# A change to a kernel

A Trainium2 kernel in Tile. Each change is traced through the code before it is run; then its result is given, and at the end why.

## The inputs

From the reference program:

~~~python
D_MODEL = 2048
BATCH = 1
SEQ = 256
DEPTH = 2
GRID_W = 64
HEAD_DIM = 128
N_MIX_HEADS = 12
N_KV_HEADS = 4
N_MEM_HEADS = 4
N_MEM = 256
NA_WIN_H = 8
NA_WIN_W = 16
Q_BLOCK = 128
D_FF = 4 * D_MODEL
ROPE_THETA = 10000.0
EPS = 1e-6
N_MIXERS = 2
N_A_LAYERS = (DEPTH + 1) // N_MIXERS
N_B_LAYERS = DEPTH // N_MIXERS
MIX_WIDTH = N_MIX_HEADS * HEAD_DIM
KV_WIDTH = N_KV_HEADS * HEAD_DIM
MEM_WIDTH = N_MEM_HEADS * HEAD_DIM
A_IN_WIDTH = 3 * MIX_WIDTH + MEM_WIDTH
B_IN_WIDTH = MIX_WIDTH + 2 * KV_WIDTH + MEM_WIDTH
CAT_WIDTH = MIX_WIDTH + MEM_WIDTH
kernel_name = "hybrid_natten_axialgqa_encoder"
_drawn_inputs = setup_inputs
def setup_inputs(seed: int = 0) -> dict:
    key = jax.random.key(seed)
    ks = jax.random.split(key, 16)
    f32 = jnp.float32
    def dense(k, shape, fan_in):
        return jax.random.normal(k, shape, f32) * (fan_in ** -0.5)
    def gain(k, shape):
        return 1.0 + 0.02 * jax.random.normal(k, shape, f32)
    return {
        "x": jax.random.normal(ks[0], (BATCH, SEQ, D_MODEL), f32),
        "mem": jax.random.normal(ks[1], (BATCH, N_MEM, D_MODEL), f32),
        "mem_norm": gain(ks[2], (D_MODEL,)),
        "attn_norm": gain(ks[3], (DEPTH, D_MODEL)),
        "mlp_norm": gain(ks[4], (DEPTH, D_MODEL)),
        "a_w_in": dense(ks[5], (N_A_LAYERS, D_MODEL, A_IN_WIDTH), D_MODEL),
        "a_rpb": 0.1 * jax.random.normal(ks[6], (N_A_LAYERS, N_MIX_HEADS, 2 * NA_WIN_H - 1, 2 * NA_WIN_W - 1), f32),
        "b_w_in": dense(ks[7], (N_B_LAYERS, D_MODEL, B_IN_WIDTH), D_MODEL),
        "b_q_norm": gain(ks[8], (N_B_LAYERS, HEAD_DIM)),
        "b_k_norm": gain(ks[9], (N_B_LAYERS, HEAD_DIM)),
        "w_mem_kv": dense(ks[10], (DEPTH, D_MODEL, 2 * MEM_WIDTH), D_MODEL),
        "w_o": dense(ks[11], (DEPTH, CAT_WIDTH, D_MODEL), CAT_WIDTH),
        "w_up": dense(ks[12], (DEPTH, D_MODEL, D_FF), D_MODEL),
        "w_down": dense(ks[13], (DEPTH, D_FF, D_MODEL), D_FF),
        "final_norm": gain(ks[14], (D_MODEL,)),
    }
def setup_inputs(seed=0):
    import zlib
    import numpy as np
    out = dict(_drawn_inputs(seed))
    spreads = {}
    factors = {'mem_norm': 8.0,
     'attn_norm': 7.34,
     'a_rpb': 3.061,
     'b_q_norm': 8.0,
     'b_k_norm': 8.0,
     'final_norm': 2.789}
    for name, (base, spread) in spreads.items():
        noise = np.random.default_rng([zlib.crc32(name.encode()), seed]).standard_normal(out[name].shape)
        drawn = base * np.exp(spread * noise) if base else spread * noise
        out[name] = __import__('jax').numpy.asarray(drawn.astype(out[name].dtype))
    for name, factor in factors.items():
        out[name] = (out[name] * factor).astype(out[name].dtype)
    return out
~~~

## The kernel

This version passes the check below. Lines that stand in the diff are not repeated here, as marked.

~~~python
import math
from contextlib import ExitStack
import numpy as np
import concourse.bass as bass
import concourse.tile as tile
from concourse import mybir
from concourse._compat import with_exitstack
F32 = mybir.dt.float32
F32R = mybir.dt.float32r
AF = mybir.ActivationFunctionType
ALU = mybir.AluOpType
AX = mybir.AxisListType
P = 128
D = 2048
SEQ = 256
NT = SEQ // P
KT = D // P
DFF = 8192
HD = 128
NH = 12
NKV = 4
NMH = 4
GRID_W = 64
WIN_H, WIN_W = 8, 16
ROWS = SEQ // GRID_W
THETA = 10000.0
EPS = 1e-6
SCALE = HD**-0.5
CH = 2048
HALF = CH // 2
# ... lines 31 to 42 stand in the diff
    def __init__(self, kind, src, acts, first, last, start, done):
        self.kind, self.src, self.acts = kind, src, acts
        self.first, self.last, self.start, self.done = first, last, start, done
@with_exitstack
def encoder_kernel(ctx: ExitStack, tc: tile.TileContext, t: dict, out: bass.AP):
    nc = tc.nc
    const = ctx.enter_context(tc.tile_pool(name="const", bufs=1))
    wpool = ctx.enter_context(tc.tile_pool(name="wpool", bufs=1))
    big = ctx.enter_context(tc.tile_pool(name="big", bufs=2))
    keep = ctx.enter_context(tc.tile_pool(name="keep", bufs=1))
    work = ctx.enter_context(tc.tile_pool(name="work", bufs=2))
# ... lines 54 to 76 stand in the diff
    pending: list = []
    LOOK = 3
    def prep_to(n):
        while state["prep"] < min(n, 2 * len(plan)):
            i = state["prep"]
# ... lines 82 to 94 stand in the diff
        pending.append((state["tick"] + n, fn, args))
    def tick():
        state["tick"] += 1
        while True:
            due = [x for x in pending if x[0] <= state["tick"]]
            if not due:
# ... lines 101 to 139 stand in the diff
        plan.append(Work("S", src, acts, 0, True, start, done))
    def add_m(srcs, acts, done):
        box = {}
        for c, src in enumerate(srcs):
            def start(w, c=c):
                if c == 0:
                    box["ps"] = [ps_acc.tile([P, 512], F32, tag="acc", name="ps_m") for _ in range(NT)]
                w.ps = box["ps"]
            plan.append(Work("M", src, acts, c * 4, c == len(srcs) - 1, start, done))
    def split(dst_hi, dst_lo, src):
        nc.scalar.activation(dst_hi, src, AF.Copy)
        nc.vector.tensor_tensor(dst_lo, src, dst_hi.bitcast(F32), op=ALU.subtract)
    def rstd_of(ss, n, name):
        w = ss.shape[-1]
        v = small.tile([P, w], F32, tag="rs_v", name=f"{name}_v")
        nc.vector.tensor_scalar(v, ss, 1.0 / n, EPS, op0=ALU.mult, op1=ALU.add)
        r = small.tile([P, w], F32, tag="rs_r", name=f"{name}_r")
        nc.gpsimd.tensor_tensor(r, v, mhalf[:, :w], op=ALU.pow)
        return r
    def transposed(dst, srcs, ks, which):
        for a in range(0, len(ks), 2):
            pt = ps_att.tile([P, 2, SEQ], F32, tag="att", name="pt_n")
            for b, k in enumerate(ks[a : a + 2]):
# ... lines 163 to 184 stand in the diff
        s = work.tile([P, SEQ], F32, tag="sum_s", name=f"{name}_s")
        nc.vector.tensor_tensor(s, ps[:, :SEQ], a, op=ALU.add)
        return s
    def attend(qT, kT, v, head, cat, bias=None, gap=1):
# ... lines 189 to 195 stand in the diff
        if bias is not None:
            over = bass.AP(tensor=bias.tensor, offset=bias.offset,
                           ap=[bias.ap[0], [2 * GRID_W, NT], [1, SEQ]])
            nc.vector.scalar_tensor_tensor(sc, sc_ps, SCALE, over, op0=ALU.mult, op1=ALU.add)
            nc.vector.tensor_reduce(nm, sc, axis=AX.X, op=ALU.max, negate=True)
            src, scale = sc, 1.0
        else:
            mx = small.tile([P, NT], F32, tag="mx", name="mx")
            nc.vector.tensor_reduce(mx, sc_ps, axis=AX.X, op=ALU.max)
            nc.vector.tensor_scalar(nm, mx, -SCALE, None, op0=ALU.mult)
            src, scale = sc_ps, SCALE
        for s in range(NT):
            nc.scalar.activation(sc[:, s, :], src[:, s, :], AF.Exp, bias=nm[:, s : s + 1], scale=scale,
                                 accum_out=sm[:, s : s + 1])
        rs = small.tile([P, NT], F32, tag="rs", name="rs")
        nc.vector.reciprocal(rs, sm)
        for s in range(NT):
            nc.vector.tensor_scalar(sc[:, s, :], sc[:, s, :], rs[:, s : s + 1], None, op0=ALU.mult)
        later(gap, attend2, sc, v, head, cat, gap)
    def attend2(sc, v, head, cat, gap):
        pt = ps_att.tile([P, NT, SEQ], F32, tag="att", name="pt_a")
        for s in range(NT):
# ... lines 218 to 294 stand in the diff
        for hd in range(g * GH, (g + 1) * GH):
            add_s(t["w_aq"][hd], get("nT"), a_q_done(hd))
# ... lines 297 to 304 stand in the diff
        s = small.tile([P, NT], F32, tag="ss0", name="ss_t")
        nc.vector.tensor_reduce(s, ssq[which], axis=AX.X, op=ALU.add)
        return s
    def o_done(layer, nb):
        def f(w):
            which = 2 * layer
            for i in range(NT):
                hs = h[:, i, nb * 512 : (nb + 1) * 512]
                nc.vector.tensor_tensor(hs, w.ps[i], hs, op=ALU.add)
                sum_squares(which, i, nb)
            if nb == 0:
                box["hT"] = big.tile([P, KT, 512], F32R, tag="big", name=f"hT{layer}")
            later(1, transposed, box["hT"], [h[:, i, :] for i in range(NT)],
                  list(range(nb * 4, nb * 4 + 4)), (G_M0, G_M1)[layer])
            if nb == 3:
                def inv():
                    v = small.tile([P, NT], F32, tag="rs_v", name="mlp_v")
                    nc.vector.tensor_scalar(v, total(which), 1.0 / D, EPS, op0=ALU.mult, op1=ALU.add)
                    box["inv"] = keep.tile([P, NT], F32, tag="inv", name="inv")
                    nc.vector.reciprocal(box["inv"], v)
                later(2, inv)
        return f
    def up_done(layer, part, m):
        def f(w):
            if m == 0 and part == 0:
                box["h1"] = big.tile([P, KT, 512], F32R, tag="big", name=f"h1_{layer}")
            h1 = box["h1"]
            s = summed(w.ps, "up")
# ... lines 333 to 339 stand in the diff
                hs = h[:, i, nb * 512 : (nb + 1) * 512]
                nc.vector.scalar_tensor_tensor(hs, w.ps[i], box["inv"][:, i : i + 1], hs,
                                               op0=ALU.mult, op1=ALU.add)
# ... lines 343 to 359 stand in the diff
        for part in range(PARTS):
            for m in range(KT):
# ... lines 362 to 383 stand in the diff
            for b in range(2):
# ... lines 385 to 393 stand in the diff
            nc.scalar.activation(y.rearrange("p a b -> p (a b)"), w.ps[i], AF.Copy, scale=box["rstd"][:, i : i + 1])
            y2 = work.tile([P, 4, HD], F32, tag="b_y2", name="b_y2")
            nc.scalar.activation(y2, y, AF.Square)
            ss = small.tile([P, 4], F32, tag="b_ss", name="b_ss")
            nc.vector.tensor_reduce(ss, y2, axis=AX.X, op=ALU.add)
            r = rstd_of(ss, HD, "b_r")
            nc.vector.tensor_tensor(y, y, r[:, :, None].to_broadcast([P, 4, HD]), op=ALU.mult)
            o = work.tile([P, 4, HD], F32, tag="b_o", bufs=3, name="b_o")
            nc.vector.tensor_tensor(o, y, cg[:, i, None, :].to_broadcast([P, 4, HD]), op=ALU.mult)
            yv = y.rearrange("p h (a b c) -> p h a b c", a=2, b=2)
            y2v = y2.rearrange("p h (a b c) -> p h a b c", a=2, b=2)
            sv = sg[:, i, :].rearrange("p (a b c) -> p a b c", a=2, b=2)
            for a in range(2):
                for b in range(2):
                    nc.vector.tensor_tensor(y2v[:, :, a, b, :], yv[:, :, a, 1 - b, :],
                                            sv[:, None, a, b, :].to_broadcast([P, 4, 32]), op=ALU.mult)
            nc.vector.tensor_tensor(o, o, y2, op=ALU.add)
# ... lines 411 to 436 stand in the diff
        for i in range(NT):
# ... lines 438 to 467 stand in the diff
def m_chunks(w):
# ... lines 469 to 474 stand in the diff
    nh = rpb.shape[0]
    cols = np.arange(GRID_W)
    c0 = np.clip(cols - WIN_W // 2, 0, GRID_W - WIN_W)
    inside = (cols[None, :] >= c0[:, None]) & (cols[None, :] < c0[:, None] + WIN_W)
    dc = np.clip(cols[None, :] - cols[:, None] + WIN_W - 1, 0, 2 * WIN_W - 2)
    res = np.full((nh, 2, GRID_W, BJ, GRID_W), MASKED, np.float32)
    for r in range(2):
        for j in range(BJ):
            dr = j + ROWS + 1 - r
            res[:, r, :, j, :] = np.where(inside[None], rpb[:, dr][:, dc], np.float32(MASKED))
    return res.reshape(nh, P, BJ * GRID_W)
def rope_angles():
    tok = np.arange(SEQ)
    half = HD // 2
    inv = np.power(np.float32(THETA), -np.arange(0, half, 2, dtype=np.float32) / np.float32(half)).astype(np.float32)
    row = (tok // GRID_W).astype(np.float32)[:, None] * inv
    col = (tok % GRID_W).astype(np.float32)[:, None] * inv
    ang = np.concatenate([row, row, col, col], axis=1)
    sign = np.repeat(np.array([-1, 1, -1, 1], np.float32), half // 2)
    return np.cos(ang).astype(np.float32), (np.sin(ang) * sign).astype(np.float32)
def kernel(**inputs):
    import concourse.bacc as _bacc
    from concourse.bass_utils import run_bass_kernel_spmd as _run
    a = {k: np.asarray(v) for k, v in inputs.items()}
    a_in, b_in = a["a_w_in"][0], a["b_w_in"][0]
    mix, memw = NH * HD, NMH * HD
    cos, sin = rope_angles()
    def by_tile(x):
# ... lines 503 to 516 stand in the diff
        "w_aq": s_chunks(a_in[:, :mix]),
        "w_ak": s_chunks(a_in[:, mix : 2 * mix]),
        "w_av": m_chunks(a_in[:, 2 * mix : 3 * mix]),
        "w_aqm": s_chunks(a_in[:, 3 * mix :]),
        "w_b": m_chunks(b_in),
    }
    for i in range(2):
        arrays[f"w_km{i}"] = s_chunks(a["w_mem_kv"][i][:, :memw])
        arrays[f"w_vm{i}"] = m_chunks(a["w_mem_kv"][i][:, memw:])
        arrays[f"w_o{i}"] = m_chunks(a["w_o"][i])
        arrays[f"w_up{i}"] = s_chunks(a["w_up"][i])
        arrays[f"w_down{i}"] = m_chunks(a["w_down"][i])
    nc = _bacc.Bacc("TRN2", target_bir_lowering=False, num_devices=1)
    t = {
        n: nc.dram_tensor(f"in_{n}", v.shape, mybir.dt.from_np(v.dtype), kind="ExternalInput").ap()
        for n, v in arrays.items()
    }
    out = nc.dram_tensor("out_0", (SEQ, D), F32, kind="ExternalOutput").ap()
    with tile.TileContext(nc) as tc:
        encoder_kernel(tc, t, out)
    r = _run(nc, [{f"in_{n}": v for n, v in arrays.items()}], core_ids=[0])
    return r.results[0]["out_0"].reshape(1, SEQ, D)
~~~

## The check

Each version is built for the chip and then run in the instruction-level simulator with its race detector on. The run must end, and the outputs must be finite and agree with the reference within bounds. A version can fail by a data race, a semaphore race, a deadlock, NaN or inf, wrong values, a read of memory that it has not written, or a refusal by the build. The simulator fills memory that was never written with NaN and refuses most reads of bytes that still belong to an earlier tile. Tile gives a tile its slot at its first write; tiles of one tag take their slots in the order in which the code first writes them, while other ready work may be reordered; a deadlock over slots is found when the kernel is built.

## Change 1, to the kernel above

~~~diff
--- before.py
+++ after.py
@@ -31,12 +31,12 @@
 PARTS = 4
 MASKED = -1e30
 C_ID = 0
-C_G = C_ID + P
-C_COS = C_G + 5 * KT
+C_COS = C_ID + P
 C_SIN = C_COS + NT * HD
 C_QN = C_SIN + NT * HD
 C_KN = C_QN + HD
 C_END = C_KN + HD
+XW = KT * SEQ
 G_MEM, G_A0, G_A1, G_M0, G_M1 = range(5)
 BJ = ROWS + 2
 class Work:
@@ -54,23 +54,20 @@
     small = ctx.enter_context(tc.tile_pool(name="small", bufs=4))
     ps_acc = ctx.enter_context(tc.tile_pool(name="ps_acc", bufs=4, space=bass.MemoryType.PSUM))
     ps_att = ctx.enter_context(tc.tile_pool(name="ps_att", bufs=4, space=bass.MemoryType.PSUM))
-    mem_raw = []
-    for i in range(NT):
-        m = wpool.tile([P, CH], F32, tag="raw", bufs=3, name=f"mem{i}")
-        nc.sync.dma_start(m, t["mem"][i * P : (i + 1) * P, :])
-        mem_raw.append(m)
+    gains = const.tile([P, 5 * KT], F32, name="gains")
+    nc.scalar.dma_start(gains, t["gains"])
+    h = keep.tile([P, NT, D], F32, name="h")
+    mem0 = h.rearrange("p a b -> p (a b)")
+    for j in range(8):
+        nc.scalar.dma_start(mem0[:, j * 512 : (j + 1) * 512], t["memT"][:, j * 512 : (j + 1) * 512])
     cst = const.tile([P, C_END], F32, name="cst")
-    nc.scalar.dma_start(cst, t["cst"])
-    h = keep.tile([P, NT, D], F32, name="h")
-    for i in range(NT):
-        nc.scalar.dma_start(h[:, i, :], t["x"][i * P : (i + 1) * P, :])
     ident = cst[:, C_ID : C_ID + P]
+    ones = const.tile([P, P], F32, name="ones")
+    nc.gpsimd.memset(ones, 1.0)
     mhalf = const.tile([P, 8], F32, name="mhalf")
-    nc.vector.memset(mhalf, -0.5)
-    sq = const.tile([P, 512], F32, name="sq")
+    nc.gpsimd.memset(mhalf, -0.5)
     def gain(which, k):
-        c = C_G + which * KT + k
-        return cst[:, c : c + 1]
+        return gains[:, which * KT + k : which * KT + k + 1]
     plan: list[Work] = []
     halves = []
     state = {"prep": 0, "tick": 0}
@@ -82,13 +79,18 @@
             c, hf = divmod(i, 2)
             if hf == 0:
                 raw = wpool.tile([P, CH], F32, tag="raw", bufs=3, name=f"raw{c}")
-                nc.sync.dma_start(raw, plan[c].src)
+                step = 512 if c == 0 else CH
+                for a in range(0, CH, step):
+                    nc.sync.dma_start(raw[:, a : a + step], plan[c].src[:, a : a + step])
                 state["raw"] = raw
             r = state["raw"][:, hf * HALF : (hf + 1) * HALF]
             hi = wpool.tile([P, HALF], F32R, tag="hi", bufs=4, name=f"hi{i}")
-            nc.scalar.activation(hi, r, AF.Copy)
             lo = wpool.tile([P, HALF], F32R, tag="lo", bufs=4, name=f"lo{i}")
-            nc.vector.tensor_tensor(lo, r, hi.bitcast(F32), op=ALU.subtract)
+            step = 512 if c == 0 else HALF
+            for a in range(0, HALF, step):
+                nc.scalar.activation(hi[:, a : a + step], r[:, a : a + step], AF.Copy)
+                nc.vector.tensor_tensor(lo[:, a : a + step], r[:, a : a + step],
+                                        hi[:, a : a + step].bitcast(F32), op=ALU.subtract)
             halves.append((hi, lo))
             state["prep"] += 1
     def later(n, fn, *args):
@@ -101,39 +103,50 @@
                 return
             pending.remove(due[0])
             due[0][1](*due[0][2])
+    def m_products(w, hf, i, hi, lo):
+        acts = w.acts()
+        for j in range(2):
+            k = w.first + hf * 2 + j
+            s = slice(j * 512, (j + 1) * 512)
+            ah = acts[:, k, i * P : (i + 1) * P]
+            al = acts[:, k, SEQ + i * P : SEQ + (i + 1) * P]
+            nc.tensor.matmul(w.ps[i], ah, hi[:, s], start=k == 0, stop=False)
+            nc.tensor.matmul(w.ps[i], ah, lo[:, s], start=False, stop=False)
+            nc.tensor.matmul(w.ps[i], al, hi[:, s], start=False, stop=k == KT - 1)
+    def s_products(w, hf, hi, lo):
+        acts, ps = w.acts(), w.ps
+        for j in range(KT // 2):
+            k = hf * (KT // 2) + j
+            s = slice(j * P, (j + 1) * P)
+            nc.tensor.matmul(ps, hi[:, s], acts[:, k, :], start=k == 0, stop=False)
+            nc.tensor.matmul(ps[:, SEQ:], lo[:, s], acts[:, k, :SEQ], start=False, stop=k == KT - 1)
     def run_plan():
         n = 0
-        for c, w in enumerate(plan):
+        for w in plan[:-2]:
             if w.start is not None:
                 w.start(w)
-            acts = w.acts()
             for hf in range(2):
                 prep_to(n + LOOK)
                 hi, lo = halves[n]
                 halves[n] = None
                 if w.kind == "S":
-                    ps = w.ps
-                    for j in range(KT // 2):
-                        k = hf * (KT // 2) + j
-                        s = slice(j * P, (j + 1) * P)
-                        nc.tensor.matmul(ps, hi[:, s], acts[:, k, :], start=k == 0, stop=False)
-                        nc.tensor.matmul(ps[:, SEQ:], lo[:, s], acts[:, k, :SEQ],
-                                         start=False, stop=k == KT - 1)
+                    s_products(w, hf, hi, lo)
                 else:
-                    for j in range(2):
-                        k = w.first + hf * 2 + j
-                        s = slice(j * 512, (j + 1) * 512)
-                        st, sp = k == 0, k == KT - 1
-                        for i in range(NT):
-                            ah = acts[:, k, i * P : (i + 1) * P]
-                            al = acts[:, k, SEQ + i * P : SEQ + (i + 1) * P]
-                            nc.tensor.matmul(w.ps[i], ah, hi[:, s], start=st, stop=False)
-                            nc.tensor.matmul(w.ps[i], ah, lo[:, s], start=False, stop=False)
-                            nc.tensor.matmul(w.ps[i], al, hi[:, s], start=False, stop=sp)
+                    for i in range(NT):
+                        m_products(w, hf, i, hi, lo)
                 n += 1
                 if hf == 1 and w.last:
                     w.done(w)
                 tick()
+        for i in range(NT):
+            for c, w in enumerate(plan[-2:]):
+                w.start(w)
+                for hf in range(2):
+                    m = n + 2 * c + hf
+                    prep_to(m + LOOK)
+                    m_products(w, hf, i, *halves[m])
+            plan[-1].done(plan[-1], i)
+            tick()
     def add_s(src, acts, done):
         def start(w):
             w.ps = ps_acc.tile([P, 512], F32, tag="acc", name="ps_s")
@@ -163,22 +176,19 @@
                 for i in range(NT):
                     nc.tensor.transpose(pt[:, b, i * P : (i + 1) * P], srcs[i][:, k * P : (k + 1) * P], ident)
             for b, k in enumerate(ks[a : a + 2]):
-                g = gain(which, k)
-                nc.scalar.activation(dst[:, k, :SEQ], pt[:, b, :], AF.Copy, scale=g)
-                nc.vector.scalar_tensor_tensor(dst[:, k, SEQ:], pt[:, b, :], g, dst[:, k, :SEQ].bitcast(F32),
-                                               op0=ALU.mult, op1=ALU.subtract)
-    def normed(rows, which, name):
-        dst = big.tile([P, KT, 512], F32R, tag="big", name=name)
-        ss = small.tile([P, NT], F32, tag="ss0", name=f"{name}_ss")
-        ys = []
-        for i in range(NT):
-            y = wpool.tile([P, CH], F32, tag="raw", bufs=3, name=f"{name}_y{i}")
-            nc.scalar.activation(y, rows[i], AF.Square, accum_out=ss[:, i : i + 1])
-            r = rstd_of(ss[:, i : i + 1], D, name)
-            nc.vector.tensor_scalar(y, rows[i], r, None, op0=ALU.mult)
-            ys.append(y)
-        transposed(dst, ys, list(range(KT)), which)
-        return dst
+                split_pair(dst, pt[:, b, :], which, k)
+    def split_pair(dst, src, which, k):
+        g = gain(which, k)
+        nc.scalar.activation(dst[:, k, :SEQ], src, AF.Copy, scale=g)
+        nc.vector.scalar_tensor_tensor(dst[:, k, SEQ:], src, g, dst[:, k, :SEQ].bitcast(F32),
+                                       op0=ALU.mult, op1=ALU.subtract)
+    def along_free(r, res):
+        dg = work.tile([P, NT, P], F32, tag="sc", bufs=3, name="diag")
+        for i in range(NT):
+            nc.vector.tensor_scalar(dg[:, i, :], ident, r[:, i : i + 1], None, op0=ALU.mult)
+        pt = ps_att.tile([P, 512], F32, tag="att", name="pt_r")
+        nc.tensor.matmul(pt[:, :SEQ], ones, dg.rearrange("p a b -> p (a b)"), start=True, stop=True)
+        nc.vector.tensor_copy(res, pt[:, :SEQ])
     def summed(ps, name):
         a = work.tile([P, SEQ], F32, tag="sum_a", name=f"{name}_a")
         nc.scalar.activation(a, ps[:, SEQ:], AF.Copy)
@@ -189,7 +199,10 @@
         sc_ps = ps_att.tile([P, NT, SEQ], F32, tag="att", name="sc_ps")
         for s in range(NT):
             i = NT - 1 - s
-            nc.tensor.matmul(sc_ps[:, s, :], qT[:, i * P : (i + 1) * P], kT, start=True, stop=True)
+            qh, ql = qT[:, i * P : (i + 1) * P], qT[:, SEQ + i * P : SEQ + (i + 1) * P]
+            nc.tensor.matmul(sc_ps[:, s, :], qh, kT[:, :SEQ], start=True, stop=False)
+            nc.tensor.matmul(sc_ps[:, s, :], qh, kT[:, SEQ:], start=False, stop=False)
+            nc.tensor.matmul(sc_ps[:, s, :], ql, kT[:, :SEQ], start=False, stop=True)
         sc = work.tile([P, NT, SEQ], F32, tag="sc", bufs=3, name="sc")
         nm = small.tile([P, NT], F32, tag="nm", name="nm")
         sm = small.tile([P, NT], F32, tag="sm", name="sm")
@@ -218,77 +231,135 @@
             i = NT - 1 - s
             for k in range(NT):
                 nc.tensor.transpose(pt[:, k, i * P : (i + 1) * P], sc[:, s, k * P : (k + 1) * P], ident)
-        pT = work.tile([P, NT, SEQ], F32, tag="pT", name="pT")
-        nc.scalar.activation(pT, pt, AF.Copy)
+        pT = work.tile([P, 2, NT, SEQ], F32R, tag="pT", name="pT")
+        split(pT[:, 0], pT[:, 1], pt)
         later(gap, attend3, pT, v, head, cat)
     def attend3(pT, v, head, cat):
         av = ps_att.tile([P, 512], F32, tag="att", name="av")
         for k in range(NT):
-            nc.tensor.matmul(av[:, :SEQ], v(k), pT[:, k, :], start=k == 0, stop=k == NT - 1)
+            nc.tensor.matmul(av[:, :SEQ], v(0, k), pT[:, 0, k, :], start=k == 0, stop=False)
+            nc.tensor.matmul(av[:, :SEQ], v(0, k), pT[:, 1, k, :], start=False, stop=False)
+            nc.tensor.matmul(av[:, :SEQ], v(1, k), pT[:, 0, k, :], start=False, stop=k == NT - 1)
         split(cat[:, head, :SEQ], cat[:, head, SEQ:], av[:, :SEQ])
     box: dict = {}
-    km = [keep.tile([P, NMH, SEQ], F32, tag=f"km{i}", name=f"km{i}") for i in range(2)]
-    vm = [keep.tile([P, NT, NMH * HD], F32, tag=f"vm{i}", name=f"vm{i}") for i in range(2)]
-    def km_done(layer, hd):
-        def f(w):
-            s = summed(w.ps, "km")
-            nc.vector.tensor_copy(km[layer][:, hd, :], s)
-        return f
-    def vm_done(layer):
-        def f(w):
-            for i in range(NT):
-                nc.scalar.activation(vm[layer][:, i, :], w.ps[i], AF.Copy)
-        return f
+    ssq = [keep.tile([P, NT, 4], F32, name=f"ssq{i}") for i in range(4)]
     def get(name):
         return lambda: box[name]
-    for layer in range(2):
+    def keys(name):
+        return keep.tile([P, NMH, 512], F32R, tag="keys", name=name)
+    def values(pool, tag, name):
+        return pool.tile([P, 2, NT, 512], F32R, tag=tag, name=name)
+    def head_of(v, hd):
+        return lambda part, kt: v[:, part, kt, hd * HD : (hd + 1) * HD]
+    def put_values(v, ps, scale=None):
+        for i in range(NT):
+            if scale is None:
+                split(v[:, 0, i, :], v[:, 1, i, :], ps[i])
+            else:
+                r = scale[:, i : i + 1]
+                nc.scalar.activation(v[:, 0, i, :], ps[i], AF.Copy, scale=r)
+                nc.vector.scalar_tensor_tensor(v[:, 1, i, :], ps[i], r, v[:, 0, i, :].bitcast(F32),
+                                               op0=ALU.mult, op1=ALU.subtract)
+    def km_done(layer, hd):
+        def f(w):
+            if layer == 0:
+                later((5, 4, 2, 1)[hd], put, w)
+            else:
+                put(w)
+        def put(w):
+            if hd == 0:
+                box["km"] = keys("km")
+            s = summed(w.ps, "km")
+            nc.vector.tensor_tensor(s, s, box["mem_row"], op=ALU.mult)
+            split(box["km"][:, hd, :SEQ], box["km"][:, hd, SEQ:], s)
+        return f
+    def vm_done(w):
+        box["vm"] = values(keep, "values", "vm")
+        put_values(box["vm"], w.ps, box["mem_col"])
+    def add_mem(layer):
         for hd in range(NMH):
             add_s(t[f"w_km{layer}"][hd], get("memT"), km_done(layer, hd))
-        add_m([t[f"w_vm{layer}"][c] for c in range(4)], get("memT"), vm_done(layer))
-        if layer == 0:
-            prev = plan[-1].done
-            def x_norm(w, prev=prev):
-                prev(w)
-                box["nT"] = normed([h[:, i, :] for i in range(NT)], G_A0, "nT0")
-            plan[-1].done = x_norm
+        add_m([t[f"w_vm{layer}"][c] for c in range(4)], get("memT"), vm_done)
+    mem_sq = work.tile([P, 512], F32, tag="b_o", bufs=3, name="mem_sq")
+    def mem_squares(j):
+        m = mem0[:, j * 512 : (j + 1) * 512]
+        if j == 0:
+            nc.scalar.activation(mem_sq, m, AF.Square)
+        else:
+            y = work.tile([P, 512], F32, tag="b_y", name="mem_y")
+            nc.scalar.activation(y, m, AF.Square)
+            nc.vector.tensor_tensor(mem_sq, mem_sq, y, op=ALU.add)
+    def mem_stats():
+        pt = ps_att.tile([P, 512], F32, tag="att", name="pt_m")
+        for i in range(NT):
+            for b in range(2):
+                nc.tensor.matmul(pt[:, i : i + 1], mem_sq[:, b * SEQ + i * P : b * SEQ + (i + 1) * P], ones[:, :1],
+                                 start=b == 0, stop=b == 1)
+        box["mem_col"] = keep.tile([P, NT], F32, name="mem_col")
+        nc.vector.tensor_copy(box["mem_col"], rstd_of(pt[:, :NT], D, "mem"))
+        box["mem_row"] = keep.tile([P, SEQ], F32, name="mem_row")
+        along_free(box["mem_col"], box["mem_row"])
+    def mem_again(j):
+        if j == 0:
+            box["memT"] = big.tile([P, KT, 512], F32R, tag="big", name="memT1")
+        m = work.tile([P, 2, SEQ], F32, tag="sc", bufs=3, name="mem_p")
+        nc.sync.dma_start(m, t["memT"][:, j * 512 : (j + 1) * 512].rearrange("p (a b) -> p a b", a=2))
+        for b in range(2):
+            split_pair(box["memT"], m[:, b, :], G_MEM, 2 * j + b)
+    def x_load():
+        for i in range(NT):
+            nc.sync.dma_start(h[:, i, :], t["x"][i * P : (i + 1) * P, :])
+        box["xT"] = []
+        for a in range(2):
+            y = work.tile([P, 8, SEQ], F32, tag="l4", name="xT")
+            nc.sync.dma_start(y.rearrange("p a b -> p (a b)"), t["xT"][:, a * XW // 2 : (a + 1) * XW // 2])
+            box["xT"].append(y)
+    def x_stats():
+        ss = small.tile([P, NT], F32, tag="ss0", name="x_ss")
+        for i in range(NT):
+            for b in range(4):
+                sq = work.tile([P, 512], F32, tag="b_y2", name="sq")
+                nc.scalar.activation(sq, h[:, i, b * 512 : (b + 1) * 512], AF.Square, accum_out=ssq[0][:, i, b : b + 1])
+        nc.vector.tensor_reduce(ss, ssq[0], axis=AX.X, op=ALU.add)
+        box["x_row"] = work.tile([P, SEQ], F32, tag="b_o", bufs=3, name="x_row")
+        along_free(rstd_of(ss, D, "x"), box["x_row"])
+        box["nT"] = big.tile([P, KT, 512], F32R, tag="big", name="nT0")
+    def x_norm(j):
+        for k in (2 * j, 2 * j + 1):
+            y = box["xT"][k // 8][:, k % 8, :]
+            nc.vector.tensor_tensor(y, y, box["x_row"], op=ALU.mult)
+            split_pair(box["nT"], y, G_A0, k)
+    add_mem(0)
     GH = 4
     def a_v_done(g):
         def f(w):
-            v = work.tile([P, NT, GH * HD], F32, tag="l4", name="va")
-            for i in range(NT):
-                nc.scalar.activation(v[:, i, :], w.ps[i], AF.Copy)
-            box["v", g] = v
+            box["v", g] = values(work, "l4", "va")
+            put_values(box["v", g], w.ps)
         return f
     def a_q_done(hd):
         def f(w):
-            q = work.tile([P, SEQ], F32, tag="b_y", name="qT")
-            a = work.tile([P, SEQ], F32, tag="sum_a", name="q_a")
-            nc.scalar.activation(a, w.ps[:, SEQ:], AF.Copy)
-            nc.vector.tensor_tensor(q, w.ps[:, :SEQ], a, op=ALU.add)
+            q = work.tile([P, 512], F32R, tag="b_y", name="qT")
+            s = summed(w.ps, "q")
+            split(q[:, :SEQ], q[:, SEQ:], s)
             box["q", hd] = q
         return f
     def a_k_done(hd):
         def f(w):
-            k = work.tile([P, SEQ], F32, tag="b_y2", name="kT")
-            a = work.tile([P, SEQ], F32, tag="sum_a", name="k_a")
-            nc.scalar.activation(a, w.ps[:, SEQ:], AF.Copy)
-            nc.vector.tensor_tensor(k, w.ps[:, :SEQ], a, op=ALU.add)
+            k = work.tile([P, 512], F32R, tag="b_y2", name="kT")
+            s = summed(w.ps, "k")
+            split(k[:, :SEQ], k[:, SEQ:], s)
             if hd == 0:
                 box["cat"] = big.tile([P, KT, 512], F32R, tag="big", name="cat0")
             b = work.tile([P, BJ * GRID_W], F32, tag="b_o", bufs=3, name="bias")
             nc.sync.dma_start(b, t["bias"][hd])
-            v = box["v", hd // GH]
-            later(1, attend, box.pop(("q", hd)), k,
-                  lambda kt: v[:, kt, (hd % GH) * HD : (hd % GH + 1) * HD], hd, box["cat"], b)
+            later(1, attend, box.pop(("q", hd)), k, head_of(box["v", hd // GH], hd % GH), hd, box["cat"], b)
         return f
     def a_qm_done(hd):
         def f(w):
-            q = work.tile([P, SEQ], F32, tag="b_y", name="qmT")
-            a = work.tile([P, SEQ], F32, tag="sum_a", name="q_a")
-            nc.scalar.activation(a, w.ps[:, SEQ:], AF.Copy)
-            nc.vector.tensor_tensor(q, w.ps[:, :SEQ], a, op=ALU.add)
-            later(1, attend, q, km[0][:, hd, :],
-                  lambda kt: vm[0][:, kt, hd * HD : (hd + 1) * HD], NH + hd, box["cat"])
+            q = work.tile([P, 512], F32R, tag="b_y", name="qmT")
+            s = summed(w.ps, "qm")
+            split(q[:, :SEQ], q[:, SEQ:], s)
+            later(1, attend, q, box["km"][:, hd, :], head_of(box["vm"], hd), NH + hd, box["cat"])
         return f
     for g in range(NH // GH):
         add_m([t["w_av"][g * 4 + c] for c in range(4)], get("nT"), a_v_done(g))
@@ -297,8 +368,8 @@
             add_s(t["w_ak"][hd], get("nT"), a_k_done(hd))
     for hd in range(NMH):
         add_s(t["w_aqm"][hd], get("nT"), a_qm_done(hd))
-    ssq = [keep.tile([P, NT, 4], F32, name=f"ssq{i}") for i in range(4)]
     def sum_squares(which, i, nb):
+        sq = work.tile([P, 512], F32, tag="b_y2", name="sq")
         nc.scalar.activation(sq, h[:, i, nb * 512 : (nb + 1) * 512], AF.Square,
                              accum_out=ssq[which][:, i, nb : nb + 1])
     def total(which):
@@ -333,7 +404,20 @@
             r = work.tile([P, SEQ], F32, tag="pT", name="relu2")
             nc.vector.scalar_tensor_tensor(r, s, 0.0, s, op0=ALU.max, op1=ALU.mult)
             split(h1[:, m, :SEQ], h1[:, m, SEQ:], r)
-        return f
+            if part == PARTS - 1 and m == KT - 1:
+                if layer == 0:
+                    for j in range(8):
+                        later(2 + 3 * j, mem_again, j)
+                else:
+                    later(2, load_gf)
+        return f
+    def load_gf():
+        box["gf"] = big.tile([P, D], F32, tag="big", name="gf")
+        nc.sync.dma_start(box["gf"], bass.AP(tensor=t["gf"].tensor, offset=t["gf"].offset, ap=[[0, P], [1, D]]))
+    def times_gf(nb):
+        s = slice(nb * 512, (nb + 1) * 512)
+        for i in range(NT):
+            nc.vector.tensor_tensor(h[:, i, s], h[:, i, s], box["gf"][:, s], op=ALU.mult)
     def down_done(layer, part, nb):
         def f(w):
             for i in range(NT):
@@ -343,17 +427,36 @@
             if part == PARTS - 1:
                 for i in range(NT):
                     sum_squares(2 * layer + 1, i, nb)
-                if layer == 0:
-                    if nb == 0:
+                if layer == 1:
+                    later(1, times_gf, nb)
+                elif nb == 3:
+                    def f2():
                         box["nT"] = big.tile([P, KT, 512], F32R, tag="big", name="nT1")
-                    later(1, transposed, box["nT"], [h[:, i, :] for i in range(NT)],
-                          list(range(nb * 4, nb * 4 + 4)), G_A1)
-                    if nb == 3:
-                        def f2():
-                            box["rstd"] = keep.tile([P, NT], F32, name="rstd1")
-                            nc.vector.tensor_copy(box["rstd"], rstd_of(total(1), D, "n1"))
-                        later(2, f2)
-        return f
+                        box["rstd"] = keep.tile([P, NT], F32, name="rstd1")
+                        nc.vector.tensor_copy(box["rstd"], rstd_of(total(1), D, "n1"))
+                    later(1, f2)
+                    for b in range(4):
+                        later(2 + 2 * b, lambda b=b: transposed(box["nT"], [h[:, i, :] for i in range(NT)],
+                                                                list(range(b * 4, b * 4 + 4)), G_A1))
+        return f
+    def finish(w, i):
+        last = slice(D - 512, D)
+        hs = h[:, i, last]
+        nc.vector.scalar_tensor_tensor(hs, w.ps[i], box["inv"][:, i : i + 1], hs, op0=ALU.mult, op1=ALU.add)
+        sum_squares(3, i, 3)
+        s = small.tile([P, 1], F32, tag="ss0", name="ss_f")
+        nc.vector.tensor_reduce(s, ssq[3][:, i, :], axis=AX.X, op=ALU.add)
+        r = rstd_of(s, D, "fin")
+        nc.vector.scalar_tensor_tensor(hs, hs, r, box["gf"][:, last], op0=ALU.mult, op1=ALU.mult)
+        for a in range(3):
+            p = h[:, i, a * 512 : (a + 1) * 512]
+            if a == 2:
+                nc.vector.tensor_scalar(p, p, r, None, op0=ALU.mult)
+            else:
+                nc.scalar.activation(p, p, AF.Copy, scale=r)
+        for a in (0, 3, 2, 1):
+            c = slice(a * 512, (a + 1) * 512)
+            (nc.sync if a > 1 else nc.scalar).dma_start(out[i * P : (i + 1) * P, c], h[:, i, c])
     def add_tail(layer):
         for nb in range(4):
             add_m([t[f"w_o{layer}"][nb * 4 + c] for c in range(4)], get("cat"), o_done(layer, nb))
@@ -362,22 +465,21 @@
                 add_s(t[f"w_up{layer}"][part * KT + m], get("hT"), up_done(layer, part, m))
             for nb in range(4):
                 add_m([t[f"w_down{layer}"][(part * 4 + nb) * 4 + c] for c in range(4)], get("h1"),
-                      down_done(layer, part, nb))
+                      finish if layer == 1 and part == PARTS - 1 and nb == 3 else down_done(layer, part, nb))
     add_tail(0)
-    def rope_tables():
-        for name, c in (("q", C_QN), ("k", C_KN)):
-            g = cst[:, c : c + HD]
-            cg = keep.tile([P, NT, HD], F32, name=f"cos_{name}")
-            sg = keep.tile([P, NT, HD], F32, name=f"sin_{name}")
-            gs = g.rearrange("p (a b c) -> p a b c", a=2, b=2)
-            for i in range(NT):
-                nc.vector.tensor_tensor(cg[:, i, :], cst[:, C_COS + i * HD : C_COS + (i + 1) * HD], g, op=ALU.mult)
-                s = cst[:, C_SIN + i * HD : C_SIN + (i + 1) * HD].rearrange("p (a b c) -> p a b c", a=2, b=2)
-                d = sg[:, i, :].rearrange("p (a b c) -> p a b c", a=2, b=2)
-                for b in range(2):
-                    nc.vector.tensor_tensor(d[:, :, b, :], s[:, :, b, :], gs[:, :, 1 - b, :], op=ALU.mult)
-            box["rope", name] = (cg, sg)
-    later(4, rope_tables)
+    def rope_tables(name, c):
+        g = cst[:, c : c + HD]
+        cg = keep.tile([P, NT, HD], F32, tag="cos", name=f"cos_{name}")
+        sg = keep.tile([P, NT, HD], F32, tag="sin", name=f"sin_{name}")
+        gs = g.rearrange("p (a b c) -> p a b c", a=2, b=2)
+        for i in range(NT):
+            nc.vector.tensor_tensor(cg[:, i, :], cst[:, C_COS + i * HD : C_COS + (i + 1) * HD], g, op=ALU.mult)
+            s = cst[:, C_SIN + i * HD : C_SIN + (i + 1) * HD].rearrange("p (a b c) -> p a b c", a=2, b=2)
+            d = sg[:, i, :].rearrange("p (a b c) -> p a b c", a=2, b=2)
+            for b in range(2):
+                nc.vector.tensor_tensor(d[:, :, b, :], s[:, :, b, :], gs[:, :, 1 - b, :], op=ALU.mult)
+        box["rope"] = (cg, sg)
+    later(20, rope_tables, "k", C_KN)
     def heads_T(src, nh, dst):
         for a in range(0, nh, 2):
             pt = ps_att.tile([P, 2, SEQ], F32, tag="att", name="pt_h")
@@ -385,9 +487,9 @@
                 for i in range(NT):
                     nc.tensor.transpose(pt[:, b, i * P : (i + 1) * P],
                                         src[i][:, (a + b) * HD : (a + b + 1) * HD], ident)
-            nc.scalar.activation(dst[:, a : a + 2, :], pt, AF.Copy)
-    def normed_heads(w, kind):
-        cg, sg = box["rope", kind]
+            split(dst[:, a : a + 2, :SEQ], dst[:, a : a + 2, SEQ:], pt)
+    def normed_heads(w):
+        cg, sg = box["rope"]
         outs = []
         for i in range(NT):
             y = work.tile([P, 4, HD], F32, tag="b_y", name="b_y")
@@ -411,26 +513,23 @@
             outs.append(o.rearrange("p a b -> p (a b)"))
         return outs
     def b_k_done(w):
-        outs = normed_heads(w, "k")
-        box["kT"] = keep.tile([P, NKV, SEQ], F32, tag="km0", name="kT1")
+        outs = normed_heads(w)
+        box["kT"] = keys("kT1")
         later(1, heads_T, outs, NKV, box["kT"])
+        later(3, rope_tables, "q", C_QN)
     def b_v_done(w):
-        v = keep.tile([P, NT, NKV * HD], F32, tag="vm0", name="vb")
-        for i in range(NT):
-            nc.scalar.activation(v[:, i, :], w.ps[i], AF.Copy, scale=box["rstd"][:, i : i + 1])
-        box["vb"] = v
+        box["vb"] = values(keep, "values", "vb")
+        put_values(box["vb"], w.ps, box["rstd"])
     def b_q_done(blk):
         def f(w):
-            outs = normed_heads(w, "q")
-            qT = work.tile([P, 4, SEQ], F32, tag="l4", name="qT1")
-            if blk == 0:
-                box["cat"] = big.tile([P, KT, 512], F32R, tag="big", name="cat1")
+            outs = normed_heads(w)
+            qT = work.tile([P, 4, 512], F32R, tag="l4", name="qT1")
             later(2, heads_T, outs, 4, qT)
             for j in range(4):
                 hd = blk * 4 + j
                 kv = hd // (NH // NKV)
                 later(3 + j, attend, qT[:, j, :], box["kT"][:, kv, :],
-                      lambda kt, kv=kv: box["vb"][:, kt, kv * HD : (kv + 1) * HD], hd, box["cat"])
+                      head_of(box["vb"], kv), hd, box["cat"])
         return f
     def b_qm_done(w):
         outs = []
@@ -438,30 +537,41 @@
             y = work.tile([P, 4, HD], F32, tag="b_y", name="b_ym").rearrange("p a b -> p (a b)")
             nc.scalar.activation(y, w.ps[i], AF.Copy, scale=box["rstd"][:, i : i + 1])
             outs.append(y)
-        qT = work.tile([P, 4, SEQ], F32, tag="l4", name="qmT1")
+        qT = work.tile([P, 4, 512], F32R, tag="l4", name="qmT1")
+        box["cat"] = big.tile([P, KT, 512], F32R, tag="big", name="cat1")
         def go():
             heads_T(outs, NMH, qT)
             for j in range(NMH):
-                later(1 if j < 2 else 2, attend, qT[:, j, :], km[1][:, j, :],
-                      lambda kt, j=j: vm[1][:, kt, j * HD : (j + 1) * HD], NH + j, box["cat"])
+                later(1 if j < 2 else 2, attend, qT[:, j, :], box["km"][:, j, :],
+                      head_of(box["vm"], j), NH + j, box["cat"])
         later(1, go)
     def blocks(nb):
         return [t["w_b"][nb * 4 + c] for c in range(4)]
+    add_mem(1)
+    add_m(blocks(5), get("nT"), b_qm_done)
     add_m(blocks(3), get("nT"), b_k_done)
     add_m(blocks(4), get("nT"), b_v_done)
     for blk in range(3):
         add_m(blocks(blk), get("nT"), b_q_done(blk))
-    add_m(blocks(5), get("nT"), b_qm_done)
     add_tail(1)
-    box["memT"] = normed(mem_raw, G_MEM, "memT")
+    box["memT"] = big.tile([P, KT, 512], F32R, tag="big", name="memT0")
+    for j in range(8):
+        if j == 1:
+            prep_to(1)
+        if j == 4:
+            prep_to(2)
+        for k in (2 * j, 2 * j + 1):
+            split_pair(box["memT"], mem0[:, k * SEQ : (k + 1) * SEQ], G_MEM, k)
+    for j in range(8):
+        later(1 + j // 2, mem_squares, j)
+    later(2, lambda: nc.sync.dma_start(cst, t["cst"]))
+    later(5, mem_stats)
+    later(5, x_load)
+    later(8, x_stats)
+    for j in range(8):
+        later(9 + j // 2, x_norm, j)
     run_plan()
     assert not pending, pending
-    gf = wpool.tile([P, CH], F32, tag="raw", bufs=3, name="gf")
-    nc.sync.dma_start(gf, bass.AP(tensor=t["gf"].tensor, offset=t["gf"].offset, ap=[[0, P], [1, D]]))
-    r = rstd_of(total(3), D, "fin")
-    for i in range(NT):
-        nc.vector.scalar_tensor_tensor(h[:, i, :], h[:, i, :], r[:, i : i + 1], gf, op0=ALU.mult, op1=ALU.mult)
-        nc.sync.dma_start(out[i * P : (i + 1) * P, :], h[:, i, :])
 def s_chunks(w):
     n = w.shape[1] // P
     return np.ascontiguousarray(w.reshape(KT, P, n, P).transpose(2, 1, 0, 3)).reshape(n, P, CH)
@@ -469,6 +579,8 @@
     k, n = w.shape
     x = w.reshape(k // D, 4, 4, P, n // 512, 512).transpose(0, 4, 1, 3, 2, 5)
     return np.ascontiguousarray(x).reshape(-1, P, CH)
+def by_feature(x):
+    return np.ascontiguousarray(x.T.reshape(KT, P, SEQ).transpose(1, 0, 2)).reshape(P, XW)
 def columns(v):
     return np.ascontiguousarray(v.reshape(KT, P).T)
 def expanded_bias(rpb):
@@ -503,14 +615,15 @@
         return x.reshape(NT, P, HD).transpose(1, 0, 2).reshape(P, NT * HD)
     cst = np.concatenate(
         [np.eye(P, dtype=np.float32)]
-        + [columns(v) for v in (a["mem_norm"], a["attn_norm"][0], a["attn_norm"][1], a["mlp_norm"][0], a["mlp_norm"][1])]
         + [by_tile(cos), by_tile(sin)]
         + [np.broadcast_to(a[n][0][None, :], (P, HD)) for n in ("b_q_norm", "b_k_norm")],
         axis=1,
     )
     arrays = {
         "x": np.ascontiguousarray(a["x"][0]),
-        "mem": np.ascontiguousarray(a["mem"][0]),
+        "xT": by_feature(a["x"][0]),
+        "memT": by_feature(a["mem"][0]),
+        "gains": np.concatenate([columns(v) for v in (a["mem_norm"], *a["attn_norm"], *a["mlp_norm"])], axis=1),
         "cst": np.ascontiguousarray(cst),
         "gf": np.ascontiguousarray(a["final_norm"]),
         "bias": expanded_bias(a["a_rpb"][0]),
~~~

### Trace

1. The diff in order.
- Constants: the gains leave `cst`, giving `C_END` = 128+256+256+128+128 = 896.
- Setup: `h` first holds memT, `cst` loads later, `ones` is new and `sq` goes.
- `prep_to`: the first chunk is split into 512-column pieces.
- `run_plan`: `m_products` and `s_products` are new; the last two chunks run per row tile.
- `split_pair` and `along_free` replace `normed`.
- Attention operands become hi/lo F32R pairs: `pT` [P,2,2,256], q/k [P,512], `values` [P,2,2,512], `keys` [P,4,512].
- Mem and x statistics become deferred work; `mem_again` rebuilds memT.
- `ssq` moves earlier; `sq` takes tag `b_y2`.
- `gf` takes tag `big`; `finish` writes the output.
- Rope tables share tags `cos` and `sin`.
- The B layer runs memory keys first and qm before k.
- The host adds `xT`, `memT` and `gains`.

2. Does `h` serve two owners safely? `mem0` is written by eight DMAs and read by the initial `split_pair` loop and by `mem_squares` at ticks 1 to 4. `later(5, x_load)` writes x afterwards in program order. Tile tracks the WAR on `h`, so the DMA waits for those readers.

3. Is `cst` written before `ident` is read? The load is due at tick 2. The first reader is `along_free`, called by `mem_stats` at tick 5. `rope_tables` for k is due at tick 20. Every read follows the write.

4. Memory statistics. `mem_sq` column b*256+token holds the squares summed over j. The two matmuls over b finish column i before column i+1 starts. The second column's start clears the bank's bits but not its data, as the Trainium skill's PSUM page states, and column 0 is already complete. `mem_row` is made from the diagonal by a matmul with `ones`. The gpsimd `pow` reads `v`, which is in SBUF.

5. Deferred km and the acc slots. The km done calls come at ticks 1, 3, 5 and 7; with (5,4,2,1) the puts fall at 6, 7, 7 and 8. `mem_row` exists from tick 5. The four acc tiles occupy the four slots, and the vm pair is first written after tick 8, when all four puts have been issued. No cycle over slots forms here.

6. The two `big` slots. The order is memT0, nT0, cat0 (memT0's slot), hT0 (nT0's), h1_0 (cat0's), memT1 (hT0's), nT1 (h1_0's), cat1 (memT1's), hT1 (nT1's), h1_1 (cat1's), gf (hT1's). `mem_again` first runs two ticks after the last up chunk is done, so hT0 is finished. Its last piece is at 2+21 = 23 ticks, inside the 32 ticks of the four down groups. nT1 is created one tick after the last down group, and its transposes end at 8 ticks, before `blocks(5)` begins at 17.

7. `keys` and `values`, one slot each. The qm attends start 2 to 3 ticks after `b_qm_done` and their `attend3` ends by 5. `b_k_done` comes 8 ticks after, `b_v_done` 16. The old tiles' readers are all issued first. For `cos`/`sin`, q's table is due 3 ticks after `b_k_done`, whose `normed_heads` has already read k's table; the first q block is 16 ticks after.

8. The other shared tags. `l4` holds two xT tiles until tick 12, then va0 from about tick 24, and va2 follows va0's attends. `b_o` holds mem_sq, x_row and later the biases within three slots. `b_y` and `b_y2` hold q/k for one tick before `attend`.

9. The tail. `plan[:-2]` runs chunks 0 and 1 of the last group for both rows. Then for i=0 and i=1 chunks 2 and 3 run; `start` with c=2 and 3 only copies `box["ps"]`. The four remaining halves fit the four `hi` and four `lo` slots, and i=1 rereads them. `k == KT - 1` stops each bank once. `times_gf` for nb 0 to 2 is due one tick after `sum_squares`, so squares precede the gain. `finish` multiplies the first three quarters by r and the last by r and gf. The values agree with the final norm.

10. Does it still fit in SBUF? `pT` doubled, `l4` doubled, and `ones` was added, so the sum is formed in bytes per partition.
- const: 320 + 3584 + 512 + 32 = 4448.
- keep: h 16384, four ssq 128, keys 8192, values 8192, mem_col 32, mem_row 1024, inv 32, rstd1 32, cos 1024, sin 1024: 36064.
- wpool: raw 3×8192, hi 4×4096, lo 4×4096: 57344.
- big: 2×32768 = 65536.
- work: sum_a 2048, sum_s 2048, sc 3×2048 = 6144, pT 2×4096 = 8192, l4 2×8192 = 16384, b_o 3×2048 = 6144, b_y 4096, b_y2 4096: 49152.
Together: 212544.

11. `small` has `bufs=4` and eight tags: rs_v, rs_r, mx, nm, sm, rs, ss0 and b_ss. Each tile is at most 16 bytes; slots are padded to 32 bytes per partition, giving 8×4×32 = 1024. The total is 213568.

12. The limit: the Trainium skill's SBUF page gives 224 KiB active less 16 KiB of DMA-descriptor scratch, 229376 − 16384 = 212992. The total exceeds it by 576 bytes. Could the padding be overcounted? Without it the small pool is (5×8 + 3×16)×4 = 352 and keep loses 72, giving 212824, which would fit by 168 bytes. The stated padding decides for the overflow. All pools are entered on `ctx` and stay open together, so none shares space with another.

13. Does the old version pass the same count? There const was 5984, keep 16384 + 16384 + 4096 + 192, wpool 57344, big 65536, work 36864, small 1024: 203808, about 9 KiB inside. So the passing code sets no higher limit.

14. Weighing. Order, slots, accumulation and values hold at every place traced. The sole fault is space: 213568 bytes against 212992, met when the pools are placed and independent of schedule. The margin is small and rests on the 32-byte padding, so a fit remains possible; the forecast is a refusal by the build for lack of SBUF.

Verdict before the run: the build refuses it (chance of passing: 42 in 100).

### Result

The version was refused by the build.

~~~text
ValueError: Not enough space for pool "small" with 1 kb per partition, max_allocated=0 in MemoryType.SB. There was 0.28125 kb per partition left
  Pool allocated at kernel.py:54
  line 649, in kernel: encoder_kernel(tc, t, out)
~~~

## Trying a fix

Step 12 found it: pool "small" needs 1 KiB beyond step 10's 212544 bytes, and 0.28125 KiB, 288 bytes, is left. At least 736 must go; one `sum_a` slot frees 1024. Separately, `later(3 + j, attend` leaves heads 9 to 11 of `cat1` unwritten when first read.

~~~diff
--- before.py
+++ after.py
@@ -191,5 +191,5 @@
         nc.vector.tensor_copy(res, pt[:, :SEQ])
     def summed(ps, name):
-        a = work.tile([P, SEQ], F32, tag="sum_a", name=f"{name}_a")
+        a = work.tile([P, SEQ], F32, tag="sum_a", bufs=1, name=f"{name}_a")
         nc.scalar.activation(a, ps[:, SEQ:], AF.Copy)
         s = work.tile([P, SEQ], F32, tag="sum_s", name=f"{name}_s")
@@ -529,5 +529,5 @@
                 hd = blk * 4 + j
                 kv = hd // (NH // NKV)
-                later(3 + j, attend, qT[:, j, :], box["kT"][:, kv, :],
+                later(3 + j // 2, attend, qT[:, j, :], box["kT"][:, kv, :],
                       head_of(box["vb"], kv), hd, box["cat"])
         return f
~~~

"small" fits with 288 bytes over; `a` is read only by the next add. With qm first, the last `b_q_done` at tick t precedes `add_tail(1)`: heads 8 and 9 are read at t+5, 10 and 11 at t+6, but `attend3` ran at t+5+j. Now it runs at t+5, t+5, t+6, t+6, just in time. Paired attends press on `sc` and `pT` slots as `b_qm_done`'s already do. A further hidden fault is the main risk. Chance of passing: 80 in 100.

The patched version passed the check.

The run confirms that every pool now fits and that the whole schedule agrees with the reference in the simulator; it was not run on a chip. The patch cures the overflow. It gives up the second `sum_a` slot, so the next copy into `a` waits for the previous add, and the one-tick spacing of the attends. Writing the sum into `a` itself would also save space. The `3 + j // 2` hunk was not tested alone.

## Why change 1 failed

A pool must fit in what the pools entered before it leave. That is the build's own rule, and the reported remainder decides, not a total taken from the SBUF page. The earlier kernel had room to spare.

The second fault is by the code: a read issued before its write cannot wait for it. In the earlier kernel, `blocks(5)` stood between the last query block and `add_tail(1)`, which gave the attends eight more ticks.

On a chip. The build refuses this version, so no program exists and nothing reaches a chip.

The trace in hindsight. The forecast was right, and steps 10 to 12 decided it. The refusal settles the padding doubt of step 12, but its "exceeds it by 576 bytes" is low: the message makes it 736. The printed lines do not explain the other 160, and either figure refuses the pool.

Step 14, "The sole fault is space", is false by the code: the layer-1 `w_o` products read heads 9, 10 and 11 of `cat1` before `attend3` writes them. No step traced that read, and no run showed it, since the build stopped first and the patched version mends both at once.

Step 8, "hold q/k for one tick before `attend`", is true of k and of the memory queries only: in the A layer q is written two ticks before its k, so it is held for three ticks. The next head's q comes at four, and the two slots still suffice.

To carry over. When a change enlarges tiles or adds new ones, add up every pool in bytes with slot padding, including the small one, the last SBUF pool entered. When it moves the work that stood between deferred writers and their reader, count the ticks of both again.
